# A change to a kernel

A Trainium2 kernel in raw Bass. Each change is traced through the code before it is run; then its result is given, and at the end why.

## The inputs

From the reference program:

~~~python
D_MODEL = 1024
BATCH = 1
SEQ = 512
DEPTH = 1
HEAD_DIM = 64
MOBA_HEADS = 8
MOBA_BLOCK = 256
MOBA_TOPK = 3
SWA_Q_HEADS = 8
SWA_KV_HEADS = 2
SWA_WINDOW = 128
N_REL_BUCKETS = 32
REL_MAX_DISTANCE = 2048
D_FF = 4 * D_MODEL
Q_CHUNK = 128
NORM_EPS = 1e-6
MOBA_WIDTH = MOBA_HEADS * HEAD_DIM
SWA_Q_WIDTH = SWA_Q_HEADS * HEAD_DIM
SWA_KV_WIDTH = SWA_KV_HEADS * HEAD_DIM
N_ATTN_HEADS = MOBA_HEADS + SWA_Q_HEADS
IN_WIDTH = 3 * MOBA_WIDTH + SWA_Q_WIDTH + 2 * SWA_KV_WIDTH + 2 * D_MODEL
kernel_name = "hybrid_moba_swa_gated_block"
_drawn_inputs = setup_inputs
def setup_inputs(seed: int = 0) -> dict:
    key = jax.random.key(seed)
    ks = jax.random.split(key, 20)
    f32 = jnp.float32
    nrm = lambda k, shape, s: jax.random.normal(k, shape, f32) * s
    return {
        "x": nrm(ks[0], (BATCH, SEQ, D_MODEL), 1.0),
        "rel_bias": nrm(ks[1], (N_REL_BUCKETS, N_ATTN_HEADS), 0.5),
        "g_mix": 1.0 + nrm(ks[2], (DEPTH, D_MODEL), 0.02),
        "w_in": nrm(ks[3], (DEPTH, D_MODEL, IN_WIDTH), D_MODEL ** -0.5),
        "b_gate": nrm(ks[4], (DEPTH, 2 * D_MODEL), 0.02),
        "q_norm_a": 1.0 + nrm(ks[5], (DEPTH, HEAD_DIM), 0.02),
        "k_norm_a": 1.0 + nrm(ks[6], (DEPTH, HEAD_DIM), 0.02),
        "q_norm_b": 1.0 + nrm(ks[7], (DEPTH, HEAD_DIM), 0.02),
        "k_norm_b": 1.0 + nrm(ks[8], (DEPTH, HEAD_DIM), 0.02),
        "sinks": nrm(ks[9], (DEPTH, SWA_Q_HEADS), 0.5),
        "w_branch_a": nrm(ks[10], (DEPTH, MOBA_WIDTH, D_MODEL), MOBA_WIDTH ** -0.5),
        "w_branch_b": nrm(ks[11], (DEPTH, SWA_Q_WIDTH, D_MODEL), SWA_Q_WIDTH ** -0.5),
        "w_out": nrm(ks[12], (DEPTH, D_MODEL, D_MODEL), D_MODEL ** -0.5),
        "g_ffn": 1.0 + nrm(ks[13], (DEPTH, D_MODEL), 0.02),
        "w_ff1": nrm(ks[14], (DEPTH, D_MODEL, D_FF), D_MODEL ** -0.5),
        "w_ff2": nrm(ks[15], (DEPTH, D_FF, D_MODEL), D_FF ** -0.5),
    }
def setup_inputs(seed=0):
    import zlib
    import numpy as np
    out = dict(_drawn_inputs(seed))
    spreads = {}
    factors = {'g_mix': 8.0,
     'b_gate': 8.0,
     'q_norm_a': 8.0,
     'k_norm_a': 8.0,
     'q_norm_b': 8.0,
     'k_norm_b': 8.0,
     'sinks': 29.841,
     'g_ffn': 8.669}
    for name, (base, spread) in spreads.items():
        noise = np.random.default_rng([zlib.crc32(name.encode()), seed]).standard_normal(out[name].shape)
        drawn = base * np.exp(spread * noise) if base else spread * noise
        out[name] = __import__('jax').numpy.asarray(drawn.astype(out[name].dtype))
    for name, factor in factors.items():
        out[name] = (out[name] * factor).astype(out[name].dtype)
    return out
~~~

## The kernel

This version passes the check below. Parts that the changes do not touch are left out, as marked.

~~~python
import numpy as np
import concourse.bass as bass
from concourse import mybir
from contextlib import ExitStack
D, S, HD, DFF = 1024, 512, 64, 4096
P = 128
KT = D // P
QT = S // P
NBUCKET, MAXDIST, WINDOW = 32, 2048, 128
# ... lines 10 to 16 stand in the diff
G_OUT = G_BRANCH + N_BRANCH
G_FF = G_OUT + N_OUT
CHUNKS = 4
PER_CHUNK = 16
N_SLABS = G_FF + CHUNKS * PER_CHUNK
LATE = G_BRANCH + 2
LOOP_FROM = LATE + 2
RAW, WS = 4, 2
# ... lines 25 to 39 stand in the diff
    ctx = ExitStack()
    with ctx:
        def sb(name, shape, dt):
            return ctx.enter_context(nc.sbuf_tensor(name, shape, dt))
        def sem(name):
            return ctx.enter_context(nc.semaphore(name))
        w_raw = sb("w_raw", [P, RAW, D], F32)
        w_hi, w_lo = sb("w_hi", [P, WS, D], R), sb("w_lo", [P, WS, D], R)
        x_hi, x_lo = sb("x_hi", [P, KT, S], R), sb("x_lo", [P, KT, S], R)
        qk_hi, qk_lo = sb("qk_hi", [P, 13, S], R), sb("qk_lo", [P, 13, S], R)
        v_parts = sb("v_parts", [P, 5, QT, 4, HD], R)
        store = sb("store", [P, 16, S], F32)
        pt_hi, pt_lo = sb("pt_hi", [P, QT, S], R), sb("pt_lo", [P, QT, S], R)
        y_both = sb("y_both", [P, S], F32)
        probs = sb("probs", [P, 4, S], F32)
        bias_m = sb("bias_m", [P, 4, S], F32)
        r_all = sb("r_all", [P, S], F32)
        ident = sb("ident", [P, P], F32)
        ones = sb("ones", [P, 1], F32)
        head_ones = pt_lo[:, 1, 0:P]
        par = sb("par", [P, N_PAR], F32)
        softmax = sb("softmax", [P, 3, 8], F32)
        neg, den, rec = (softmax[:, j, :] for j in range(3))
        bank = [ctx.enter_context(nc.psum_tensor(f"bank{i}", [P, 512], F32)) for i in range(8)]
        xsq = [store[:, j, :] for j in (8, 9, 10, 11)]
# ... lines 65 to 73 stand in the diff
        tabw = probs[0:NBUCKET + 1, 2, 0:NH]
        tmp_a, tmp_b = probs[:, 0, :], probs[:, 1, :]
        arrived = [sem(f"slab_arrived{i}") for i in range(RAW)]
        x_arrived = [sem(f"x_arrived{i}") for i in range(KT)]
        par_arrived = sem("par_arrived")
        tab_arrived = sem("tab_arrived")
# ... lines 80 to 82 left out
        const_ready, ident_ready = sem("const_ready"), sem("ident_ready")
        par_ready = sem("par_ready")
        w_hi_ready, w_lo_ready = sem("w_hi_ready"), sem("w_lo_ready")
        slab_done = sem("slab_done")
# ... lines 87 to 92 left out
        ms_done, ms_ready, r_root_ready, r_ready = (sem(n) for n in ("ms_done", "ms_ready", "r_root_ready", "r_ready"))
        tab_done, tab_copied = sem("tab_done"), sem("tab_copied")
        pre_ready, pre_v_ready = sem("pre_ready"), sem("pre_v_ready")
        sq_ready, ss_done, ss_read = sem("sq_ready"), sem("ss_done"), sem("ss_read")
        sq_lo_ready = sem("sq_lo_ready")
        root_ready, fix_ready = sem("root_ready"), sem("fix_ready")
        qk_hi_ready, qk_lo_ready = sem("qk_hi_ready"), sem("qk_lo_ready")
        vt_done, v_hi_ready, v_lo_ready = sem("vt_done"), sem("v_hi_ready"), sem("v_lo_ready")
# ... lines 101 to 109 left out
        x2_arrived = [sem(f"x2_arrived{i}") for i in range(KT)]
# ... lines 111 to 117 left out
        def qk_count(slab):
            return sum(kind != "v" for kind in QKV_KIND[:slab])
        def v_count(slab):
            return sum(kind == "v" for kind in QKV_KIND[:slab])
# ... lines 122 to 128 stand in the diff
        HEADS = [slice(0, HD), slice(HD, P)]
        def units(step):
            p, qt = step // QT, QT - 1 - step % QT
            return [(2 * step + e, 2 * p + e, e, qt) for e in range(2)]
# ... lines 133 to 138 left out
        def branch_banks(n):
            return (bank[3], bank[1]) if n % 2 else (bank[0], bank[4])
# ... lines 141 to 147 left out
        def _(sp):
# ... lines 149 to 159 left out
            def load_rest(g):
                sp.dma_start(w_raw[:, g, FIRST * P:D], slabs[g][:, FIRST * P:D]).then_inc(arrived[g], 16)
            def load_bias(i):
# ... lines 163 to 166 left out
                at, n = (T_B, 2 * P) if i < 8 else (T_A, S)
                src = bass.AP(tensor=tab_dram.tensor, offset=i * N_TAB + at, ap=[[1, P], [1, n]])
                sp.dma_start(bias_m[:, i % 4, 0:n], src).then_inc(bias_arrived[i % 4], 16)
            sp.dma_start(par[:, :], params).then_inc(par_arrived, 16)
            for k in range(KT):
                sp.dma_start(store[:, k, :], x_t[k]).then_inc(x_arrived[k], 16)
                if k == 0:
                    load_first(0)
                if k == 1:
                    load_rest(0)
            load_first(1)
            load_rest(1)
# ... lines 179 to 188 stand in the diff
                    load_bias(g - G_GATE - 3)
                    load_bias(g - G_GATE - 2)
                if G_BRANCH + 6 <= g < G_OUT + 6:
                    n = g - G_BRANCH - 6
                    sp.wait_ge(acc_read, read(G_BRANCH + n))
                    sp.dma_start(store[:, n, :], x_t[n]).then_inc(x2_arrived[n], 16)
# ... lines 195 to 202 left out
            for n in range(KT - 1):
                sp.wait_ge(out_ready, n + 1)
                sp.dma_start(out[n], store[:, 8 + n, :]).then_inc(out_stored, 16)
            for h, part in enumerate(HALF_TOKENS):
                sp.wait_ge(out_ready, KT + h)
                sp.dma_start(out[KT - 1][:, part], store[:, 8 + KT - 1, part]).then_inc(out_stored, 16)
            sp.wait_ge(out_stored, 16 * (KT + 1))
        @block.gpsimd
        def _(pool):
# ... lines 212 to 215 left out
            def split_lo(g, count):
                pool.wait_ge(w_hi_ready, count)
                pool.tensor_tensor(w_lo[:, g % WS, :], w_raw[:, g % RAW, :],
                                   w_hi[:, g % WS, :].bitcast(F32), ALU.subtract).then_inc(w_lo_ready, 1)
            for g in range(2):
                pool.wait_ge(w_hi_ready, 2 * g + 2)
                for k in range(FIRST, KT, FIRST):
                    part = slice(P * k, P * (k + FIRST))
                    pool.tensor_tensor(w_lo[:, g, part], w_raw[:, g, part], w_hi[:, g, part].bitcast(F32),
                                       ALU.subtract).then_inc(w_lo_ready if g and k + FIRST == KT else rest_ready, 1)
            def qk_split_lo(g):
                t, n = QKV_TILE[g], qk_count(g)
                pool.wait_ge(qk_hi_ready, n + 1)
                pool.tensor_tensor(qk_lo[:, t, :], pre[n % 2], qk_hi[:, t, :].bitcast(F32),
                                   ALU.subtract).then_inc(qk_lo_ready, 1)
            def normalise(step):
                for u, i, e, qt in units(step):
                    n = P * key_tiles(i, qt)[1]
                    pool.wait_ge(rec_ready, step + 1)
                    pool.tensor_scalar(probs[:, u % 4, 0:n], probs[:, u % 4, 0:n], rec[:, u % 8:u % 8 + 1], 1.0,
                                       ALU.mult, ALU.mult).then_inc(probs_ready, 1)
            def y_lo(p):
                pool.wait_ge(y_hi_ready, p + 1)
                pool.tensor_tensor(qk_lo[:, y_tile(p), :], y_both[:, :], qk_hi[:, y_tile(p), :].bitcast(F32),
# ... lines 240 to 248 stand in the diff
                if step >= 3 and step % 2:
                    s = G_GATE + 2 + (step - 3) // 2
                    split_lo(s, s + 3)
                if step >= 8 and step % 4 == 0:
# ... lines 253 to 259 left out
        def _(act):
            def split_hi(g, c=None):
                at = 0 if c is None else c * PER_CHUNK
                act.wait_ge(arrived[g % RAW], 16 * (g // RAW + 1) + (0 if c is None else c * (16 * PER_CHUNK // RAW)))
                if g >= WS:
                    act.wait_ge(slab_done, at + (g - WS + 1))
                act.activation(w_hi[:, g % WS, :], w_raw[:, g % RAW, :], ACT.Copy).then_inc(w_hi_ready, 1)
            def hi_part(g, part, loaded):
                act.wait_ge(loaded, 16)
                act.activation(w_hi[:, g, part], w_raw[:, g, part], ACT.Copy).then_inc(w_hi_ready, 1)
            act.preload_act_table_set("natural_log_exp_and_others")
            act.wait_ge(par_arrived, 16)
            for k in range(KT):
                if k == 1:
                    hi_part(0, slice(0, FIRST * P), first_arrived[0])
                if k == 2:
                    hi_part(0, slice(FIRST * P, D), arrived[0])
                act.wait_ge(x_arrived[k], 16)
                act.activation(x_hi[:, k, :], store[:, k, :], ACT.Copy,
                               scale=par[:, C_MIX + k:C_MIX + k + 1]).then_inc(x_hi_ready, 1)
            hi_part(1, slice(0, FIRST * P), first_arrived[1])
            hi_part(1, slice(FIRST * P, D), arrived[1])
            for k in range(KT):
                if k == 3:
                    split_hi(2)
                if k > 4:
# ... lines 286 to 299 stand in the diff
                act.activation(out_, out_, ACT.Exp, scale=-0.5).then_inc(ready, 1)
# ... lines 301 to 352 stand in the diff
                    if i < 8:
                        if u >= 4:
                            act.wait_ge(pt_done, u - 3)
                        act.activation(probs[:, u % 4, n:n + 1], par[:, C_SINK + i:C_SINK + i + 1],
                                       ACT.Copy).then_inc(sink_ready, 1)
# ... lines 358 to 363 left out
            def probs_t_hi(step):
                for u, i, e, qt in units(step):
                    nk = key_tiles(i, qt)[1]
                    act.wait_ge(pt_done, u + 1)
                    act.activation(pt_hi[:, u % 4, 0:P * nk], bank[5 + e][:, 0:P * nk], ACT.Copy).then_inc(pt_hi_ready, 1)
            def gate(n):
                for j in (n, 8 + n):
                    act.wait_ge(acc_read, read(G_GATE + j))
                    act.activation(store[:, j, :], store[:, j, :], ACT.Sigmoid,
                                   bias=par[:, C_BGATE + j:C_BGATE + j + 1]).then_inc(gate_ready, 1)
            def y_parts(p):
                for i in (2 * p, 2 * p + 1):
# ... lines 376 to 378 left out
                    act.activation(y_part(i), y_bank(i % 2)[HD:P, :], ACT.Copy).then_inc(y_part_ready, 1)
            def y_hi(p):
                act.wait_ge(y_sum_ready, 2 * p + 2)
                act.activation(qk_hi[:, y_tile(p), :], y_both[:, :], ACT.Copy).then_inc(y_hi_ready, 1)
            act.wait_ge(par_ready, 3)
# ... lines 384 to 390 stand in the diff
                    split_hi(G_GATE + 2 + (step - 2) // 2)
                if step >= 6 and step % 4 == 2:
                    y_parts(step // 4 - 1)
                if step >= 6 and step % 4 == 3:
                    y_hi(step // 4 - 1)
                if 0 < step < STEPS:
# ... lines 397 to 399 left out
            y_parts(NH // 2 - 1)
            y_hi(NH // 2 - 1)
            for n in range(N_BRANCH):
# ... lines 403 to 406 left out
                act.activation(x_hi[:, n, :], tmp_a, ACT.Copy).then_inc(m_hi_ready, 1)
            for n in range(N_OUT):
                act.wait_ge(acc_read, read(G_OUT + n))
                act.activation(qk_hi[:, n, :], store[:, n, :], ACT.Copy,
                               scale=par[:, C_FFN + n:C_FFN + n + 1]).then_inc(x1_hi_ready, 1)
# ... lines 412 to 414 left out
                act.activation((tmp_a, tmp_b)[n % 2] if n else r_all[:, :], store[:, n, :],
                               ACT.Square).then_inc(x1sq_ready, 1)
            def up(j, c, last=False):
                g = G_FF + j
                at = c * PER_CHUNK
                act.wait_ge(slab_done, at + (g + 1))
                act.activation(tmp_a, bank[g % 2][:, :], ACT.Relu).then_inc(relu_ready, 1)
# ... lines 422 to 426 left out
                act.activation(x_hi[:, j, :], tmp_b, ACT.Copy).then_inc(u_hi_ready, 1)
# ... lines 428 to 438 left out
        def _(dve):
            dve.memset(ones[:, :], 1.0 / D).then_inc(const_ready, 1)
# ... lines 441 to 444 left out
            last.then_inc(const_ready, 1)
            dve.memset(tabw[NBUCKET:NBUCKET + 1, :], MASK).then_inc(const_ready, 1)
            dve.wait_ge(par_arrived, 16)
            for a in (1, 3):
                col = par[:, C_NORM + a:C_NORM + a + 1]
                dve.tensor_scalar(col, col, HD ** -0.5, None, ALU.mult).then_inc(par_ready, 1)
            sinks = par[:, C_SINK:C_SINK + 8]
            dve.tensor_scalar(sinks, sinks, -1.0, None, ALU.mult).then_inc(par_ready, 1)
            def split_first(g):
                part = slice(0, FIRST * P)
                dve.wait_ge(w_hi_ready, 2 * g + 1)
                dve.tensor_tensor(w_lo[:, g, part], w_raw[:, g, part], w_hi[:, g, part].bitcast(F32),
                                  ALU.subtract).then_inc(first_ready, 1)
            for k in range(KT):
# ... lines 459 to 461 left out
                dve.scalar_tensor_tensor(out=x_lo[:, k, :], in0=store[:, k, :],
                                         scalar=par[:, C_MIX + k:C_MIX + k + 1],
                                         in1=x_hi[:, k, :].bitcast(F32), op0=ALU.mult,
                                         op1=ALU.subtract).then_inc(x_lo_ready, 1)
            split_first(1)
            for k in range(1, KT):
# ... lines 468 to 470 left out
                dve.tensor_tensor(x_sum, x_sum, xsq[k % 4], ALU.add).then_inc(xsum_ready, 1)
            def refine(out_, root_, square, x, ready, count):
                dve.scalar_tensor_tensor(out=out_, in0=square, scalar=-0.5, in1=x, op0=ALU.mult,
                                         op1=ALU.mult).then_inc(ready, 1)
                dve.wait_ge(ready, count - 1)
# ... lines 476 to 553 stand in the diff
                if qt == QT - 1:
                    dve.wait_ge(bias_arrived[i % 4], 16 * (i // 4 + 1))
                if u >= 4:
                    dve.wait_ge(pt_done, u - 3)
                dve.tensor_tensor_reduce(
                    out=probs[:, u % 4, 0:n], in0=bank[3 + e][:, 0:n], in1=bias_m[:, i % 4, 0:n],
                    scale=-1.0, scalar=par[:, C_SINK + i:C_SINK + i + 1] if i < 8 else 3e38,
                    op0=ALU.add, op1=ALU.min, accum_out=neg[:, u % 8:u % 8 + 1]).then_inc(max_ready, 1)
# ... lines 562 to 565 left out
            def probs_t_lo(u, i, e, qt):
                n = P * key_tiles(i, qt)[1]
                dve.wait_ge(pt_hi_ready, u + 1)
                dve.tensor_tensor(pt_lo[:, u % 4, 0:n], bank[5 + e][:, 0:n], pt_hi[:, u % 4, 0:n].bitcast(F32),
                                  ALU.subtract).then_inc(pt_lo_ready, 1)
            def gate_scale(j):
                dve.wait_ge(slab_done, G_GATE + j + 1)
                dve.tensor_tensor(store[:, j, :], bank[j % 2][:, :], r_all[:, :],
                                  ALU.mult).then_inc(acc_read, 1)
            def y_sums(p):
                for i in (2 * p, 2 * p + 1):
# ... lines 577 to 579 left out
                    dve.tensor_tensor(y_both[HEADS[i % 2], :], y_bank(i % 2)[0:HD, :], y_part(i),
                                      ALU.add).then_inc(y_sum_ready, 1)
            def y_lo(p):
                dve.wait_ge(y_hi_ready, p + 1)
                dve.tensor_tensor(qk_lo[:, y_tile(p), :], y_both[:, :], qk_hi[:, y_tile(p), :].bitcast(F32),
                                  ALU.subtract).then_inc(y_lo_ready, 1)
            dve.wait_ge(par_ready, 3)
# ... lines 587 to 602 left out
            for n in range(N_BRANCH):
                g = G_BRANCH + n
                dve.wait_ge(slab_done, g + 1)
# ... lines 606 to 608 left out
                dve.tensor_tensor(tmp_a, branch_banks(n)[1][:, :], store[:, n, :],
                                  ALU.mult).then_inc(part_ready, 1)
                dve.tensor_tensor(tmp_b, branch_banks(n)[0][:, :], store[:, 8 + n, :],
                                  ALU.mult).then_inc(acc_read, 1)
                if g + 2 == LATE:
                    dve.wait_ge(w_hi_ready, LATE + 3)
                    dve.wait_ge(w_lo_ready, LATE - 1)
                    dve.tensor_tensor(w_lo[:, LATE % WS, :], w_raw[:, LATE % RAW, :],
                                      w_hi[:, LATE % WS, :].bitcast(F32), ALU.subtract).then_inc(w_lo_ready, 1)
                dve.wait_ge(part_ready, n + 1)
                dve.wait_ge(acc_read, read(g))
                dve.tensor_tensor(tmp_a, tmp_a, tmp_b, ALU.add).then_inc(m_ready, 1)
                dve.wait_ge(m_hi_ready, n + 1)
                dve.tensor_tensor(x_lo[:, n, :], tmp_a, x_hi[:, n, :].bitcast(F32),
                                  ALU.subtract).then_inc(m_lo_ready, 1)
            for n in range(N_OUT):
                g = G_OUT + n
                dve.wait_ge(slab_done, g + 1)
                dve.wait_ge(x2_arrived[n], 16)
                dve.tensor_tensor(store[:, n, :], bank[5 + n % 2][:, :], store[:, n, :],
                                  ALU.add).then_inc(acc_read, 1)
                dve.memset(store[:, 8 + n, :], 0.0)
                dve.wait_ge(x1_hi_ready, n + 1)
                dve.scalar_tensor_tensor(out=qk_lo[:, n, :], in0=store[:, n, :],
                                         scalar=par[:, C_FFN + n:C_FFN + n + 1],
                                         in1=qk_hi[:, n, :].bitcast(F32), op0=ALU.mult,
                                         op1=ALU.subtract).then_inc(x1_lo_ready, 1)
                if n:
# ... lines 637 to 639 left out
                    dve.tensor_tensor(r_all[:, :], r_all[:, :], (tmp_a, tmp_b)[n % 2],
                                      ALU.add).then_inc(x1sum_ready, 1)
            def up(j, c):
# ... lines 643 to 646 left out
                dve.tensor_tensor(tmp_b, tmp_a, tmp_a, ALU.mult).then_inc(acc_read, 1)
                dve.wait_ge(u_hi_ready, c * 8 + (j + 1))
                dve.tensor_tensor(x_lo[:, j, :], tmp_b, x_hi[:, j, :].bitcast(F32),
                                  ALU.subtract).then_inc(u_lo_ready, 1)
            with dve.Fori(0, CHUNKS - 1) as c:
                for j in range(8):
                    up(j, c)
                for n in range(8):
                    g = G_FF + 8 + n
                    dve.wait_ge(slab_done, c * PER_CHUNK + (g + 1))
                    dve.tensor_tensor(store[:, 8 + n, :], bank[g % 2][:, :], store[:, 8 + n, :],
                                      ALU.add).then_inc(acc_read, 1)
            dve.wait_ge(ms2_done, 1)
            dve.tensor_scalar(r_all[:, :], bank[6][:, :], EPS, None, ALU.add).then_inc(ms2_ready, 1)
            dve.wait_ge(ms2_ready, 1)
            dve.reciprocal(r_all[:, :], r_all[:, :]).then_inc(r2_ready, 1)
            for j in range(8):
                up(j, CHUNKS - 1)
            for n in range(8):
# ... lines 666 to 668 left out
                dve.tensor_tensor(o, o, r_all[:, :], ALU.mult).then_inc(scaled_ready, 1)
                dve.wait_ge(scaled_ready, n + 1)
                dve.tensor_tensor(o, o, store[:, n, :], ALU.add).then_inc(rest_sum_ready, 1)
                dve.wait_ge(rest_sum_ready, n + 1)
                for h, part in enumerate(HALF_TOKENS if n == 7 else [slice(0, S)]):
                    if n < 7 or h:
                        dve.wait_ge(slab_done, g + 1)
# ... lines 676 to 679 left out
                    dve.tensor_tensor(tmp_a[:, part], bank[2 if h else g % 2][:, part], r_all[:, part],
                                      ALU.mult).then_inc(acc_read, 1)
                    dve.wait_ge(acc_read, read(g) + h)
                    dve.tensor_tensor(o[:, part], tmp_a[:, part], o[:, part], ALU.add).then_inc(out_ready, 1)
        @block.tensor
        def _(pe):
# ... lines 686 to 693 left out
            def weight(g, kt):
                c = slice(P * kt, P * kt + P)
                return w_hi[:, g % WS, c], w_lo[:, g % WS, c]
            def slab_part(g, acc, moving, kts, start=True, stop=True):
                return products(acc[:, :], [weight(g, kt) + moving(kt) for kt in kts], start, stop)
            def from_x(kt):
                return x_hi[:, kt, :], x_lo[:, kt, :]
            def from_qk(kt):
                return qk_hi[:, kt, :], qk_lo[:, kt, :]
            def head_norm_sum(g):
                n = qk_count(g)
                pe.wait_ge(sq_lo_ready, n + 1)
# ... lines 706 to 730 stand in the diff
            for _ in range(WARM_UP):
# ... lines 732 to 747 stand in the diff
                            pe.wait_ge(first_ready, g + 1)
                        elif g and kt >= KT - FIRST:
                            pe.wait_ge(w_lo_ready, 1)
                        else:
                            pe.wait_ge(rest_ready, N_REST * g + kt // FIRST)
# ... lines 753 to 773 stand in the diff
                    pe.wait_ge(max_ready, 2 * step)
                for a in range(3):
                    for u, i, e, qt in units(step):
                        k0, nk = key_tiles(i, qt)
                        q = (qk_lo if a == 1 else qk_hi)[HEADS[e], q_tile(i), P * qt:P * qt + P]
                        k = (qk_lo if a == 2 else qk_hi)[HEADS[e], k_tile(i), P * k0:P * (k0 + nk)]
                        last = pe.matmul(bank[3 + e][:, 0:P * nk], q, k, start=(a == 0), stop=(a == 2))
# ... lines 781 to 791 left out
            def values(step):
                for u, i, e, qt in units(step):
# ... lines 794 to 799 left out
                    for j in range(nk):
# ... lines 801 to 804 left out
                        last = pe.matmul(y_bank(e)[0:HD, qs], v_parts[:, v, k0 + j, 2 * e, :], pt_lo[:, u % 4, part],
# ... lines 806 to 808 left out
            def gate_part(j, kts, stop):
                g = G_GATE + j
                if kts[0] == 0:
                    pe.wait_ge(w_lo_ready, g)
                    if j < 2:
                        qkv_read(g - 3)
                    else:
                        pe.wait_ge(acc_read, read(g - 2))
# ... lines 817 to 824 stand in the diff
                kts = [0, 1, 2, 3] if step % 2 == 0 else [4, 5, 6, 7]
                gate_part(step // 2, kts, step % 2 == 1)
# ... lines 827 to 834 stand in the diff
                if kts[0] == 0:
                    pe.wait_ge(w_lo_ready, g)
                    if n == 0:
                        pe.wait_ge(acc_read, read(g - 2))
                    elif n == 1:
                        pe.wait_ge(max_ready, 2 * STEPS)
                    else:
                        pe.wait_ge(acc_read, read(g - 2))
                slab_part(g, branch_banks(n)[0], lambda kt: from_qk(Y_B + kt), kts, kts[0] == 0, kts[-1] == 3)
            def branch_a(n, kts):
                last = slab_part(G_BRANCH + n, branch_banks(n)[1], lambda kt: from_qk(Y_A + kt - 4), kts,
                                 kts[0] == 4, kts[-1] == 7)
                if kts[-1] == 7:
                    last.then_inc(slab_done, 1)
# ... lines 849 to 852 left out
            pe.wait_ge(max_ready, 2 * STEPS)
            pe.wait_ge(y_lo_ready, NH // 2 - 1)
# ... lines 855 to 859 left out
            pe.wait_ge(y_lo_ready, NH // 2)
# ... lines 861 to 865 left out
            for n in range(N_OUT):
# ... lines 867 to 870 left out
                for kt in range(KT):
                    if n == 0:
                        pe.wait_ge(m_lo_ready, kt + 1)
                    last = slab_part(g, bank[5 + n % 2], from_x, [kt], kt == 0, kt == KT - 1)
                last.then_inc(slab_done, 1)
            def feed_forward(c, last_chunk=False):
                at = c * PER_CHUNK
                for j in range(8):
# ... lines 879 to 881 left out
                    for kt in range(KT):
                        if j == 0:
                            pe.wait_ge(x1_lo_ready, kt + 1)
                        last = slab_part(g, bank[g % 2], from_qk, [kt], kt == 0, kt == KT - 1)
                    last.then_inc(slab_done, 1)
                for n in range(8):
# ... lines 888 to 896 left out
                    for kt in range(KT):
                        if n == 0:
                            pe.wait_ge(u_lo_ready, c * 8 + (kt + 1))
                        last = slab_part(g, bank[g % 2], from_x, [kt], kt == 0, kt == KT - 1)
                    last.then_inc(slab_done, 1)
# ... lines 902 to 904 left out
            mean_square(r_all[:, :], bank[6]).then_inc(ms2_done, 1)
# ... lines 906 to 913 left out
def distance_onehot():
    hot = np.zeros((NBUCKET + 1, N_TAB), np.float32)
# ... lines 916 to 920 left out
def as_slabs(w):
    n = w.shape[1] // P
    return w.reshape(KT, P, n, P).transpose(2, 1, 0, 3).reshape(n, P, D)
def kernel(**inputs):
    import concourse.bacc as bacc
    from concourse.bass_utils import run_bass_kernel_spmd
    a = {k: np.asarray(v) for k, v in inputs.items()}
    order_b = [t + 4 * e for t in range(4) for e in range(2)]
    w_in = a["w_in"][0]
    wa = 8 * HD
    at = np.cumsum([0, wa, wa, wa, wa, 2 * HD, 2 * HD, D])
    qa, ka, va, qb, kb, vb, ga, gb = (w_in[:, i:j] for i, j in zip(at, [*at[1:], w_in.shape[1]]))
# ... lines 933 to 939 stand in the diff
    ff2 = np.stack([as_slabs(w) for w in a["w_ff2"][0].reshape(CHUNKS, D, D)])
    slabs = np.concatenate([as_slabs(w_qkv), as_slabs(w_branch), as_slabs(a["w_out"][0]),
                            np.concatenate([ff1, ff2], axis=1).reshape(CHUNKS * PER_CHUNK, P, D)])
    def columns(v):
        return v.reshape(-1, P).T
    def twice(v):
        return np.tile(v.reshape(-1, 1), (2, 1))
    params = np.concatenate(
        [columns(a["g_mix"]), columns(a["g_ffn"]), columns(a["b_gate"]), twice(a["k_norm_b"]),
         twice(a["q_norm_b"]), twice(a["k_norm_a"]), twice(a["q_norm_a"]),
         np.tile(a["sinks"].reshape(1, 8)[:, order_b], (P, 1))], axis=1)
# ... lines 951 to 964 left out
~~~

## The check

Each version is built for the chip and then run in the instruction-level simulator with its race detector on. The run must end, and the outputs must be finite and agree with the reference within bounds. A version can fail by a data race, a semaphore race, a deadlock, NaN or inf, wrong values, a read of memory that it has not written, or a refusal by the build. The simulator fills memory that was never written with NaN and refuses most reads of bytes that still belong to an earlier tile. The race detector takes semaphore waits and drains, with what follows from them, as order. Queue order serves between TensorE's matmuls and transposes, except in the row-tile case below; on another engine it does not order a compute instruction's write after an earlier compute instruction's read, whatever the distance. It also counts as data races, when nothing orders them, two engines on one PSUM bank and 32-partition quadrant, reads included; two matmuls from different row tiles of one tiling mode into one bank and quadrant; and two Pool instructions in which different Q7 cores both read or both write the same 16 partitions, the cores being counted from each operand's start partition. A wait on an engine's compute instruction covers its earlier compute instructions. Most reads of SBUF or PSUM bytes last written under another tensor's name are refused, padding included.

## Change 1, to the kernel above

~~~diff
--- before.py
+++ after.py
@@ -10,7 +10,6 @@
 EPS = 1e-6
 MASK = -1e30
 NH = 16
-KV_B, V_B = 0, 5
 N_QKV, N_GATE, N_BRANCH, N_OUT = 18, 16, 8, 8
 G_GATE = N_QKV
 G_BRANCH = G_GATE + N_GATE
@@ -25,15 +24,15 @@
 FIRST = 2
 N_REST = KT // FIRST - 1
 WARM_UP = 10
-QKV_KIND = ["k", "q", "q", "q", "q", "v"] + ["k", "q"] * 4 + ["v"] * 4
-QKV_TILE = [0, 1, 2, 3, 4, 0] + [5, 9, 6, 10, 7, 11, 8, 12] + [1, 2, 3, 4]
-K_SLAB = {t: g for g, t in enumerate(QKV_TILE) if QKV_KIND[g] == "k"}
+QKV_KIND = ["k", "q", "q", "v", "q", "v", "q", "v"] + ["k", "q"] * 4 + ["v"] * 2
+QKV_TILE = [0, 1, 2, 0, 3, 1, 4, 2] + [5, 9, 6, 10, 7, 11, 8, 12] + [3, 4]
+FIRST_A = 8
 Y_B, Y_A = 1, 9
 C_MIX, C_FFN, C_BGATE, C_NORM, C_SINK, N_PAR = 0, 8, 16, 32, 36, 44
 T_A, T_B, N_TAB = 0, 640, 1024
 STEPS = 4 * NH // 2
 def norm_column(slab):
-    return C_NORM + (0 if slab < V_B else 2) + (QKV_KIND[slab] == "q")
+    return C_NORM + (0 if slab < FIRST_A else 2) + (QKV_KIND[slab] == "q")
 def build(nc, x_t, slabs, params, table, onehot, tab_dram, out):
     F32, R = mybir.dt.float32, mybir.dt.float32r
     ALU, ACT = mybir.AluOpType, mybir.ActivationFunctionType
@@ -65,9 +64,11 @@
         x_sum = store[:, 12, :]
         r_inv_sq = store[:, 11, :]
         r_root, r_root_sq = store[:, 6, :], store[:, 10, :]
-        sq, mean_sq, root, root_sq, fix = (store[:, j, :] for j in (14, 15, 8, 7, 9))
+        sq, mean_sq = [store[:, j, :] for j in (14, 3)], [store[:, j, :] for j in (15, 0)]
+        root, root_sq = [store[:, j, :] for j in (8, 1)], [store[:, j, :] for j in (7, 2)]
+        fix = store[:, 9, :]
         pre = [store[:, 13, :], store[:, 5, :]]
-        sq_hi, sq_lo = pt_hi[:, 0, :], pt_lo[:, 0, :]
+        sq_hi, sq_lo = [pt_hi[:, j, :] for j in (0, 1)], [pt_lo[:, j, :] for j in (0, 2)]
         pre_v = store[:, 10, :]
         tab = bias_m[0:NH, 0:2, :].rearrange("p a n -> p (a n)")
         hot = probs[0:NBUCKET + 1, 0:2, :].rearrange("p a n -> p (a n)")
@@ -122,7 +123,9 @@
         def read(g):
             return g - N_QKV + 1
         def acc(g):
-            return bank[{3: 5, 4: 6, 5: 7}.get(g, g % 3)]
+            return bank[(0, 1, 2, 6, 7)[g % 5]]
+        def is_v(g):
+            return QKV_KIND[g] == "v"
         N_QK, N_V = qk_count(N_QKV), v_count(N_QKV)
         def key_tiles(i, qt):
             return QT - 1 - qt, min(2, qt + 1) if i < 8 else qt + 1
@@ -179,10 +182,10 @@
             sp.dma_start(hot, onehot).then_inc(tab_arrived, 16)
             sp.dma_start(tabw[0:NBUCKET, :], table).then_inc(tab_arrived, 16)
             for g in range(2, G_FF):
-                if g == 14:
+                if g == 16:
                     sp.wait_ge(tab_copied, 2)
                     sp.dma_start(tab_dram, tab).then_inc(tab_stored, 16)
-                if g == 16:
+                if g == 17:
                     for i in range(4):
                         load_bias(i)
                 if g >= G_GATE + 7 and (g - G_GATE - 3) % 2 == 0 and g - G_GATE - 3 < NH:
@@ -240,9 +243,9 @@
                                    ALU.subtract).then_inc(y_lo_ready, 1)
             for s in range(2, G_GATE + 2):
                 split_lo(s, s + 3)
-                g = s - 4 if s <= V_B + 3 else s - 3
-                if 0 <= g < N_QKV and QKV_KIND[g] != "v":
-                    qk_split_lo(g)
+                for g in {5: (0, 1), 6: (2,)}.get(s, (s - 4,) if s > 6 else ()):
+                    if not is_v(g):
+                        qk_split_lo(g)
             for step in range(STEPS + 1):
                 if step >= 1:
                     normalise(step - 1)
@@ -286,14 +289,12 @@
                     act.wait_ge(xsum_ready, k - 4)
                 act.activation(xsq[k % 4] if k else x_sum, store[:, k, :], ACT.Square).then_inc(xsq_ready, 1)
             def qkv_square(g):
-                if QKV_KIND[g] != "v":
-                    n = qk_count(g)
-                    act.wait_ge(slab_done, g + 1)
-                    if n:
-                        act.wait_ge(sq_lo_ready, n)
-                        act.wait_ge(ss_done, n)
-                    act.activation(sq_hi, acc(g)[:, :], ACT.Square).then_inc(sq_ready, 1)
-                    act.activation(sq, acc(g)[:, :], ACT.Square).then_inc(sq_ready, 1)
+                n = qk_count(g)
+                act.wait_ge(slab_done, g + 1)
+                if n >= 2:
+                    act.wait_ge(ss_done, n - 1)
+                act.activation(sq_hi[n % 2], acc(g)[:, :], ACT.Square).then_inc(sq_ready, 1)
+                act.activation(sq[n % 2], acc(g)[:, :], ACT.Square).then_inc(sq_ready, 1)
             def power(out_, square, in_, ready, count):
                 act.activation(out_, in_, ACT.Ln).then_inc(ready, 1)
                 act.wait_ge(ready, count - 2)
@@ -301,52 +302,44 @@
                 act.wait_ge(ready, count - 1)
                 act.activation(square, out_, ACT.Square).then_inc(ready, 1)
             def qkv_hi(g):
-                t = QKV_TILE[g]
-                if QKV_KIND[g] != "v":
-                    act.wait_ge(pre_ready, qk_count(g) + 1)
-                    n = qk_count(g) % 2
-                    act.activation(qk_hi[:, t, :], pre[n], ACT.Copy).then_inc(qk_hi_ready, 1)
-                else:
-                    act.wait_ge(vt_done, v_count(g) + 1)
-                    act.activation(v_parts[:, t, :, 0::2, :],
-                                   bank[5][:, :].rearrange("p (t e d) -> p t e d", t=QT, e=2),
-                                   ACT.Copy).then_inc(v_hi_ready, 1)
+                n, t = qk_count(g), QKV_TILE[g]
+                act.wait_ge(pre_ready, n + 1)
+                act.activation(qk_hi[:, t, :], pre[n % 2], ACT.Copy).then_inc(qk_hi_ready, 1)
+            def v_hi(g):
+                act.wait_ge(vt_done, v_count(g) + 1)
+                act.activation(v_parts[:, QKV_TILE[g], :, 0::2, :],
+                               bank[5][:, :].rearrange("p (t e d) -> p t e d", t=QT, e=2),
+                               ACT.Copy).then_inc(v_hi_ready, 1)
             def qkv_root(g):
-                if QKV_KIND[g] != "v":
-                    n = qk_count(g)
-                    act.wait_ge(ss_read, n + 1)
-                    if n:
-                        act.wait_ge(fix_ready, 2 * n)
-                    power(root, root_sq, mean_sq, root_ready, 3 * n + 3)
-            for g in range(N_QKV):
-                if g and QKV_KIND[g - 1] == "v":
-                    qkv_hi(g - 1)
-                if g == 1:
-                    split_hi(3)
+                n = qk_count(g)
+                act.wait_ge(ss_read, n + 1)
+                if n >= 2:
+                    act.wait_ge(fix_ready, 2 * (n - 1))
+                power(root[n % 2], root_sq[n % 2], mean_sq[n % 2], root_ready, 3 * n + 3)
+            split_hi(3)
+            qkv_square(0)
+            qkv_square(1)
+            for g in range(2, N_QKV):
+                split_hi(g + 2)
+                if not is_v(g):
+                    qkv_square(g)
                 if g == 2:
-                    qkv_square(3)
-                elif g not in (3, 4, 7):
-                    qkv_square(g)
-                if g in (2, 3, 5):
-                    split_hi(g + 3)
+                    qkv_root(0)
+                    qkv_root(1)
                 if g == 3:
-                    qkv_square(4)
-                if g > 6:
-                    split_hi(g + 2)
-                if g == 1:
-                    qkv_root(0)
-                    split_hi(4)
-                    qkv_square(2)
-                if g == 4:
+                    qkv_hi(0)
+                    qkv_hi(1)
+                if g >= 4 and not is_v(g - 2):
+                    qkv_hi(g - 2)
+                if g >= 6 and is_v(g - 1):
+                    v_hi(g - 1)
+                if g == 5:
+                    v_hi(3)
+                if g >= 3 and not is_v(g - 1):
+                    qkv_root(g - 1)
+                if g == 3:
                     act.wait_ge(ms_ready, 1)
                     power(r_root, r_root_sq, r_inv_sq, r_root_ready, 3)
-                    split_hi(7)
-                if g and QKV_KIND[g - 1] != "v":
-                    qkv_hi(g - 1)
-                if g == 6:
-                    qkv_square(7)
-                if g:
-                    qkv_root(g)
             def exps(step):
                 for u, i, e, qt in units(step):
                     n = P * key_tiles(i, qt)[1]
@@ -384,7 +377,7 @@
             for step in range(STEPS + 2):
                 if step == 0:
                     exps(0)
-                    qkv_hi(N_QKV - 1)
+                    v_hi(N_QKV - 1)
                 if step >= 2:
                     probs_t_hi(step - 2)
                 if step >= 2 and step % 2 == 0:
@@ -476,78 +469,81 @@
                 dve.scalar_tensor_tensor(out=out_, in0=out_, scalar=1.5, in1=root_, op0=ALU.add,
                                          op1=ALU.mult).then_inc(ready, 1)
             def qk_split_squares(g):
-                if QKV_KIND[g] != "v":
-                    n = qk_count(g)
-                    dve.wait_ge(sq_ready, 2 * n + 2)
-                    if n:
-                        dve.wait_ge(ss_done, n)
-                    dve.tensor_tensor(sq_lo, sq, sq_hi.bitcast(F32), ALU.subtract).then_inc(sq_lo_ready, 1)
+                n = qk_count(g)
+                dve.wait_ge(sq_ready, 2 * n + 2)
+                if n >= 2:
+                    dve.wait_ge(ss_done, n - 1)
+                dve.tensor_tensor(sq_lo[n % 2], sq[n % 2], sq_hi[n % 2].bitcast(F32),
+                                  ALU.subtract).then_inc(sq_lo_ready, 1)
+            def x_mean_square():
+                dve.wait_ge(ms_done, 1)
+                dve.tensor_scalar(r_inv_sq, bank[5][:, :], EPS, None, ALU.add).then_inc(ms_ready, 1)
+                dve.wait_ge(ms_ready, 1)
             def qk_mean(g):
-                if QKV_KIND[g] != "v":
-                    n = qk_count(g)
-                    dve.wait_ge(ss_done, n + 1)
-                    if n == 0:
-                        dve.wait_ge(ms_done, 1)
-                        dve.tensor_scalar(r_inv_sq, bank[6][:, :], EPS, None, ALU.add).then_inc(ms_ready, 1)
-                        dve.wait_ge(ms_ready, 1)
-                    else:
-                        dve.wait_ge(fix_ready, 2 * n)
-                    dve.scalar_tensor_tensor(out=mean_sq, in0=r_inv_sq, scalar=EPS, in1=bank[3 + n % 2][:, :],
-                                             op0=ALU.mult, op1=ALU.add).then_inc(ss_read, 1)
-            def qk_refine(g):
-                if QKV_KIND[g] != "v":
-                    n = qk_count(g)
-                    dve.wait_ge(root_ready, 3 * n + 3)
-                    if n:
-                        dve.wait_ge(pre_ready, n)
-                    refine(fix, root, root_sq, mean_sq, fix_ready, 2 * n + 2)
+                n = qk_count(g)
+                dve.wait_ge(ss_done, n + 1)
+                if n >= 2:
+                    dve.wait_ge(fix_ready, 2 * (n - 1))
+                dve.scalar_tensor_tensor(out=mean_sq[n % 2], in0=r_inv_sq, scalar=EPS, in1=bank[3 + n % 2][:, :],
+                                         op0=ALU.mult, op1=ALU.add).then_inc(ss_read, 1)
             def qk_norm(g):
-                if QKV_KIND[g] != "v":
-                    n = qk_count(g)
-                    dve.wait_ge(fix_ready, 2 * n + 2)
-                    if n >= 2:
-                        dve.wait_ge(qk_lo_ready, n - 1)
-                    dve.wait_ge(par_ready, 2)
-                    c = norm_column(g)
-                    to = pre[n % 2][:, ::-1] if QKV_KIND[g] == "k" else pre[n % 2]
-                    dve.scalar_tensor_tensor(out=to, in0=acc(g)[:, :], scalar=par[:, c:c + 1],
-                                             in1=fix, op0=ALU.mult, op1=ALU.mult).then_inc(pre_ready, 1)
+                n = qk_count(g)
+                dve.wait_ge(root_ready, 3 * n + 3)
+                if n:
+                    dve.wait_ge(pre_ready, n)
+                refine(fix, root[n % 2], root_sq[n % 2], mean_sq[n % 2], fix_ready, 2 * n + 2)
+                dve.wait_ge(fix_ready, 2 * n + 2)
+                if n >= 2:
+                    dve.wait_ge(qk_lo_ready, n - 1)
+                dve.wait_ge(par_ready, 2)
+                c = norm_column(g)
+                to = pre[n % 2][:, ::-1] if QKV_KIND[g] == "k" else pre[n % 2]
+                dve.scalar_tensor_tensor(out=to, in0=acc(g)[:, :], scalar=par[:, c:c + 1],
+                                         in1=fix, op0=ALU.mult, op1=ALU.mult).then_inc(pre_ready, 1)
             def v_scale(g):
-                if QKV_KIND[g] == "v":
-                    n = v_count(g)
-                    dve.wait_ge(slab_done, g + 1)
-                    dve.wait_ge(r_ready, 2)
-                    if n:
-                        dve.wait_ge(v_lo_ready, n)
-                    dve.tensor_tensor(pre_v[:, ::-1], acc(g)[:, :], r_all[:, :], ALU.mult).then_inc(pre_v_ready, 1)
+                n = v_count(g)
+                dve.wait_ge(slab_done, g + 1)
+                dve.wait_ge(r_ready, 2)
+                if n:
+                    dve.wait_ge(vt_done, n)
+                dve.tensor_tensor(pre_v[:, ::-1], acc(g)[:, :], r_all[:, :], ALU.mult).then_inc(pre_v_ready, 1)
             def v_split_lo(g):
-                if QKV_KIND[g] == "v":
-                    t = QKV_TILE[g]
-                    dve.wait_ge(v_hi_ready, v_count(g) + 1)
-                    dve.tensor_tensor(v_parts[:, t, :, 1::2, :],
-                                      bank[5][:, :].rearrange("p (t e d) -> p t e d", t=QT, e=2),
-                                      v_parts[:, t, :, 0::2, :].bitcast(F32),
-                                      ALU.subtract).then_inc(v_lo_ready, 1)
-            for g in range(N_QKV):
-                if g and QKV_KIND[g - 1] == "v":
-                    v_split_lo(g - 1)
-                v_scale(g)
-                early = g <= 4 or g == 7
-                if not early:
-                    qk_refine(g - 1)
-                qk_split_squares(g)
-                if g and early:
-                    qk_refine(g - 1)
-                if g:
-                    qk_norm(g - 1)
-                qk_mean(g)
-                if g == V_B - 1:
+                t = QKV_TILE[g]
+                dve.wait_ge(v_hi_ready, v_count(g) + 1)
+                dve.tensor_tensor(v_parts[:, t, :, 1::2, :],
+                                  bank[5][:, :].rearrange("p (t e d) -> p t e d", t=QT, e=2),
+                                  v_parts[:, t, :, 0::2, :].bitcast(F32),
+                                  ALU.subtract).then_inc(v_lo_ready, 1)
+            def table_half(h):
+                dve.wait_ge(tab_done, h + 1)
+                dve.tensor_copy(tab[:, S * h:S * h + S], bank[5][0:NH, :]).then_inc(tab_copied, 1)
+            qk_split_squares(0)
+            qk_split_squares(1)
+            x_mean_square()
+            qk_mean(0)
+            qk_mean(1)
+            for g in range(2, N_QKV):
+                if g == 4:
                     dve.wait_ge(r_root_ready, 3)
                     refine(r_all[:, :], r_root, r_root_sq, r_inv_sq, r_ready, 2)
-                if g == 9:
-                    dve.wait_ge(tab_done, 1)
-                    dve.tensor_copy(tab[:, 0:S], bank[7][0:NH, :]).then_inc(tab_copied, 1)
-                    dve.tensor_copy(tab[:, S:N_TAB], bank[6][0:NH, :]).then_inc(tab_copied, 1)
+                    v_scale(3)
+                if not is_v(g):
+                    qk_split_squares(g)
+                elif g > 3:
+                    v_scale(g)
+                if g == 2:
+                    qk_norm(0)
+                    qk_norm(1)
+                if g == 5:
+                    v_split_lo(3)
+                if g >= 6 and is_v(g - 1):
+                    v_split_lo(g - 1)
+                if g >= 3 and not is_v(g - 1):
+                    qk_norm(g - 1)
+                if not is_v(g):
+                    qk_mean(g)
+                if g in (10, 11):
+                    table_half(g - 10)
             def scores_max(u, i, e, qt):
                 n = P * key_tiles(i, qt)[1]
                 dve.wait_ge(scores_done, u + 1)
@@ -706,25 +702,35 @@
                 if n >= 2:
                     pe.wait_ge(ss_read, n - 1)
                 o = bank[3 + n % 2][:, :]
-                pe.matmul(o, head_ones, sq_hi, start=True, stop=False)
-                pe.matmul(o, head_ones, sq_lo, start=False, stop=True).then_inc(ss_done, 1)
+                pe.matmul(o, head_ones, sq_hi[n % 2], start=True, stop=False)
+                pe.matmul(o, head_ones, sq_lo[n % 2], start=False, stop=True).then_inc(ss_done, 1)
             def v_transpose(g):
                 pe.wait_ge(pre_v_ready, v_count(g) + 1)
                 if v_count(g):
                     pe.wait_ge(v_lo_ready, v_count(g))
+                else:
+                    pe.wait_ge(ms_ready, 1)
                 for t in range(QT):
                     last = pe.transpose(bank[5][:, P * t:P * t + P], pre_v[:, P * t:P * t + P], ident[:, :])
                 last.then_inc(vt_done, 1)
             def after(g):
-                if QKV_KIND[g] == "v":
+                if is_v(g):
                     v_transpose(g)
                 else:
                     head_norm_sum(g)
             def qkv_read(g):
-                if QKV_KIND[g] == "v":
+                if is_v(g):
                     pe.wait_ge(pre_v_ready, v_count(g) + 1)
                 else:
                     pe.wait_ge(pre_ready, qk_count(g) + 1)
+            def table_product(h):
+                if h:
+                    pe.wait_ge(tab_copied, 1)
+                else:
+                    pe.wait_ge(tab_arrived, 32)
+                    pe.wait_ge(const_ready, 3)
+                    pe.wait_ge(v_lo_ready, v_count(8))
+                pe.matmul(bank[5][0:NH, :], tabw, hot[:, S * h:S * h + S], start=True, stop=True).then_inc(tab_done, 1)
             def mean_square(total, out_):
                 return pe.matmul(out_[:, :], ones[:, :].to_broadcast([P, P]), total, start=True, stop=True)
             pe.wait_ge(const_ready, 1)
@@ -732,16 +738,13 @@
                 pe.matmul(bank[7][:, 0:P], ones[:, :].to_broadcast([P, P]), ones[:, :].to_broadcast([P, P]), start=True, stop=True)
             pe.wait_ge(const_ready, 3)
             pe.wait_ge(ident_ready, 2)
-            AFTER = {2: 7, 3: 6, 4: 5, 5: 6, 6: 7, 7: 7, 8: 5, 9: 4, 10: 4, 11: 4, 12: 4, 13: 4, 14: 4}
+            AFTER = {(3, 0): 0, (3, 2): 1, (3, 6): 2, (5, 4): 3, (5, 5): 4}
+            AFTER.update({(g, 5): g - 1 for g in range(6, N_QKV)})
             for g in range(N_QKV):
                 if g > 1:
                     pe.wait_ge(w_lo_ready, g)
-                if g > 8:
-                    qkv_read(g - 3)
-                elif g > 5:
-                    qkv_read(g - 6)
-                if g == 4:
-                    pe.wait_ge(ms_ready, 1)
+                if g >= 5:
+                    qkv_read(g - 5)
                 for kt in range(KT):
                     if g < 2:
                         if kt < FIRST:
@@ -753,21 +756,15 @@
                     if g == 0:
                         pe.wait_ge(x_lo_ready, kt + 1)
                     last = slab_part(g, acc(g), from_x, [kt], kt == 0, kt == KT - 1)
-                    if g == 2 and kt == 2:
+                    if (g, kt) == (2, KT - 1):
                         pe.wait_ge(xsum_ready, KT - 1)
-                        mean_square(x_sum, bank[6]).then_inc(ms_done, 1)
-                        after(0)
-                    if g == 8 and kt == 6:
-                        pe.wait_ge(tab_arrived, 32)
-                        qkv_read(4)
-                        qkv_read(5)
-                        pe.matmul(bank[7][0:NH, :], tabw, hot[:, 0:S], start=True, stop=True)
-                        pe.matmul(bank[6][0:NH, :], tabw, hot[:, S:N_TAB], start=True,
-                                  stop=True).then_inc(tab_done, 1)
-                    if g == V_B + 1 and kt == 5:
-                        qkv_read(3)
-                    if g >= 2 and kt == AFTER.get(g, 3 if QKV_KIND[g - 1] != "v" else 5):
-                        after(g - 1)
+                        mean_square(x_sum, bank[5]).then_inc(ms_done, 1)
+                    if (g, kt) in AFTER:
+                        if AFTER[g, kt] == N_QKV - 2:
+                            pe.wait_ge(tab_copied, 2)
+                        after(AFTER[g, kt])
+                    if (g, kt) in ((10, 2), (11, 2)):
+                        table_product(g - 10)
                 last.then_inc(slab_done, 1)
             def scores(step):
                 if step:
@@ -817,8 +814,15 @@
                 last = slab_part(g, bank[j % 2], from_x, kts, kts[0] == 0, stop)
                 if stop:
                     last.then_inc(slab_done, 1)
-            pe.wait_ge(qk_lo_ready, N_QK)
+            pe.wait_ge(qk_lo_ready, qk_count(FIRST_A))
+            pe.wait_ge(ss_read, N_QK)
             for step in range(STEPS):
+                if step == 2:
+                    pe.wait_ge(pre_ready, N_QK)
+                    pe.wait_ge(pre_v_ready, N_V)
+                    pe.wait_ge(v_lo_ready, N_V)
+                if step == STEPS // 2:
+                    pe.wait_ge(qk_lo_ready, N_QK)
                 if step >= 2:
                     probs_transpose(step - 2)
                 scores(step)
@@ -827,8 +831,6 @@
                 if step == 0:
                     after(N_QKV - 1)
                 if step >= 2:
-                    if step == 2:
-                        pe.wait_ge(v_lo_ready, N_V)
                     values(step - 2)
             def branch_b(n, kts=(0, 1, 2, 3)):
                 g = G_BRANCH + n
@@ -933,7 +935,9 @@
     qb = qb.reshape(D, 8, HD)[:, order_b].reshape(D, wa)
     ka, qa = ka.reshape(D, 4, P), qa.reshape(D, 4, P)
     kq = [t[:, p] for p in range(4) for t in (ka, qa)]
-    w_qkv = np.concatenate([kb, qb, vb, *kq, va, ga, gb], axis=1)
+    qb, va = qb.reshape(D, 4, P), va.reshape(D, 4, P)
+    w_qkv = np.concatenate([kb, qb[:, 0], qb[:, 1], vb, qb[:, 2], va[:, 0], qb[:, 3], va[:, 1], *kq,
+                            va[:, 2], va[:, 3], ga, gb], axis=1)
     branch_b = a["w_branch_b"][0].reshape(8, HD, D)[order_b].reshape(wa, D)
     w_branch = np.concatenate([branch_b, a["w_branch_a"][0]], axis=0)
     ff1 = as_slabs(a["w_ff1"][0]).reshape(CHUNKS, 8, P, D)
~~~

### Trace

1. The diff, hunk by hunk.
- Constants: KV_B and V_B go. QKV_KIND becomes k q q v q v q v, (k q)x4, v v. `FIRST_A = 8` picks the norm column.
- Scratch: sq, mean_sq, root, root_sq become pairs over store slots 14/3, 15/0, 8/1, 7/2. sq_hi uses pt_hi 0/1 and sq_lo uses pt_lo 0/2.
- acc(g) becomes banks 0,1,2,6,7 by g%5.
- SP: the table store moves to g==16 and the bias loads to g==17.
- Pool: new schedule for qk_split_lo.
- ACT: square/root/hi loops are rewritten, with depth two.
- DVE: x_mean_square on bank5, a merged qk_norm, and table_half(h) on bank5 at g 10 and 11.
- PE: new AFTER map, `qkv_read(g - 5)`, table_product(h) at (10,2) and (11,2), and mean square into bank5.
- PE steps: the waits are spread over steps 0, 2 and 16.
- Host: w_qkv columns are reordered.

2. Does the column order match QKV_KIND? The concat is kb, qb0, qb1, vb, qb2, va0, qb3, va1, k/q x4, va2, va3. Tiles 0,1,2,0,3,1,4,2,... agree, and slabs 8 to 15 take the A norms. The order is consistent.

3. New slots overlay the x tiles. Is store[3] (sq[1]) free at qkv_square(1)? The ACT square of x tile 3 is covered by `act.wait_ge(xsum_ready, k - 4)` at k=7: three sums are done, and the third consumed square 3. DVE's x_lo reads are covered by slab_done, since PE waited for x_lo_ready up to 8. mean_sq[1]=store[0], root[1]=store[1] and root_sq[1]=store[2] are written after ms_done, behind `pe.wait_ge(xsum_ready, KT - 1)`. These are clean.

4. Pair reuse at n. sq and sq_hi wait for ss_done n-1, so the sum of n-2 has finished. mean_sq and root wait for fix_ready 2(n-1), which covers both refine steps of n-2. fix waits for pre_ready n. pre waits for qk_lo_ready n-1. Banks 3/4 wait for ss_read n-1. For n=2 these values are 1, 2, 2, 1, 1, and all cover the right predecessor.

5. acc banks: slab 5 reuses bank0 behind qkv_read(0), i.e. pre_ready 1. That follows ACT's two squares through root_ready. A V slab is read by DVE only, and pre_v_ready covers it. Closed.

6. Do the first trips run?
- PE reaches (2,7) and sends ms_done once the xsum waits are met.
- DVE has done qk_split_squares(0) and (1), reads bank5, then in qk_mean(0) waits for ss_done 1.
- PE (3,0) issues after(0) and (3,2) issues after(1). Slab 3 needs w_hi(3), from `split_hi(3)` at slab_done 2.
- DVE g=2 then supplies sq_lo 3, which (3,6) needs. ACT square(2) needs ss_done 1, already there.
- DVE's qk_norm(2) needs qk_lo_ready 1, from Pool at s=5 after split_lo(5). That needs ACT split_hi(5), slab_done 4, and PE finishes slab 3 without it.
- (5,4) needs pre_v_ready 1, given by v_scale(3) at the top of DVE g=4. (5,5) needs sq_lo 4, next on DVE.
- (6,5) needs v_lo_ready 1, from DVE g=5, where v_scale(5) needs slab_done 6, vt_done 1 and r_ready 2, which v_scale(3) has already waited for.
The start flows.

7. Bank5's order: ms (ms_ready 1), V transposes 3, 5 and 7 (each behind v_lo_ready), then table_product(0) at (10,2) behind v_lo_ready v_count(8)=3. The last of those V splits is DVE v_split_lo(7) at g=8, before any DVE wait on slab 10. table_product(0) can issue, given SP's table loads.

8. Middle trip: who frees bank5 for table_product(1)? On PE at (11,2), `if h: pe.wait_ge(tab_copied, 1)`. The printed increment of tab_copied is in table_half, called by DVE at `if g in (10, 11): table_half(g - 10)`. In trip g=10 the DVE order is: qk_split_squares(10), qk_norm(9), then `if not is_v(g): qk_mean(g)`, and only then table_half(0).

9. What does qk_mean(10) need? QKV_KIND[10] is "k". Non-V slabs before 10 are 0,1,2,4,6,8,9, so qk_count(10)=7. `dve.wait_ge(ss_done, n + 1)` therefore wants 8. head_norm_sum supplies ss_done: slab 0 gives 1, 1 gives 2, 2 gives 3, 4 gives 4, 6 gives 5, 8 gives 6, 9 gives 7, 10 gives 8.

10. Where is head_norm_sum(10) issued? `AFTER.update({(g, 5): g - 1 for g in range(6, N_QKV)})` puts it at (11,5). after(9) sits at (10,5) and gives only 7. PE's stream at slab 11 is kt 0, 1, 2, then table_product(1) with its wait for tab_copied 1, then kt 3, 4, 5, then after(10).

11. The cycle is closed. PE at (11,2) waits for tab_copied 1. DVE issues that copy only after qk_mean(10), which waits for ss_done 8. PE issues the matmul that posts 8 only at (11,5), behind its own wait. PE's LDWEIGHTS pull-ahead does not help: the Trainium skill's TensorE page says matmuls stay in program order, and the wait blocks the ones behind it. Could DVE already be past it? No, since ss_done is exactly 7 then. Another increment of tab_copied would be needed, and SP's `sp.wait_ge(tab_copied, 2)` at slab 16 matches exactly two table_half calls.

12. Could PE be blocked earlier in slab 11 or in 10? Slab 10 needs qkv_read(5), pre_v_ready 2, already given. (10,5) needs sq_lo for slab 9, from DVE g=9 after qk_mean(8), whose sum is at (9,5). Slab 11 needs qkv_read(6), also given. SP loads through slab 15 before its wait. So the engines do arrive at the blocked point.

13. Other places. (12,5) and later follow the same pattern with no cross wait. v_transpose(16) is guarded by tab_copied 2. With qk_lo_ready N_QK moved to step 16, pre[1]=store[5] is overwritten by gate_scale(5). That follows w_lo_ready waits of slab 20 and up, which cover Pool's qk_split_lo(15) at s=19. No fault there.

14. Weighing. No race was found in the code executed before slab 11. The hang holds on every schedule, because it follows from program order on two queues and fixed counts. The forecast is that PE and DVE wait on each other at slab 11, as a deadlock.

Verdict before the run: it deadlocks (chance of passing: 3 in 100).

### Result

The version deadlocked.

~~~text
DeadlockException: Deadlock detected!
simulate(): machine quiescent with 40 timeline(s) still parked — deadlock:
  core 0 I-1914: parked on SemWait { wait: SyncWait { sync_type: semaphore, id: 144, ant_name: Some("ss_done"), wait_mode: sem_ge_imm, wait_value: Some(8), wait_reg: None }, receive_overhead_ns: 11 }
  core 0 I-3248: parked on SemWait { wait: SyncWait { sync_type: semaphore, id: 140, ant_name: Some("tab_copied"), wait_mode: sem_ge_imm, wait_value: Some(1), wait_reg: None }, receive_overhead_ns: 29 }
  core 0 I-427: parked on SemWait { wait: SyncWait { sync_type: semaphore, id: 123, ant_name: Some("w_hi_ready"), wait_mode: sem_ge_imm, wait_value: Some(16), wait_reg: None }, receive_overhead_ns: 35 }
[cut]
~~~

## Trying a fix

Step 11 of the trace found this fault. The parked wait of I-1914, `ss_done` 8, is the one in `qk_mean(10)`; that of I-3248, `tab_copied` 1, is the one in `table_product(1)`. The `w_hi_ready` 16 wait is likely a follower; the list is cut. Copying the first half before `qk_mean(10)` breaks the cycle.

~~~diff
--- before.py
+++ after.py
@@ -541,8 +541,8 @@
                 if g >= 3 and not is_v(g - 1):
                     qk_norm(g - 1)
+                if g in (10, 11):
+                    table_half(g - 10)
                 if not is_v(g):
                     qk_mean(g)
-                if g in (10, 11):
-                    table_half(g - 10)
             def scores_max(u, i, e, qt):
                 n = P * key_tiles(i, qt)[1]
~~~

`table_half(0)` now needs only `tab_done` 1, posted at (10, 2), and the `qk_norm(9)` before it needs the sum from (10, 5). Neither lies behind the wait at (11, 2). `table_half(1)` waits for the product that this copy releases. Bank 5 keeps its guards, `tab_copied` 1 and 2, and no count changes. The remaining risk is a fault after slab 11 that the deadlock hid, above all in left-out lines of the step loop. Chance of passing: 85 in 100.

The patched version passed the check.

The pass confirms the forecast: with the first copy ahead of `qk_mean(10)`, both queues get through slab 11, and no hidden fault showed. The patch cures the deadlock; the patched version was not run on a chip. It keeps the whole change and gives up only the freedom to issue `qk_mean(11)` before the second copy. Moving `table_product(1)` behind `after(10)` at (11, 5) would also mend it, untested.

## Why change 1 failed

The deciding rule comes from the code: each engine's stream runs in order, so a wait must not stand ahead of an instruction that its own release depends on.

Before the change, the two table products went to banks 7 and 6 back to back, with no wait for a copy between them. DVE's copies could then follow `qk_mean` safely. Sharing bank 5 made the second product wait for the first copy.

A chip would hang too (not run): the semaphore waits are unsatisfiable, and the Trainium skill's page on debugging hangs lists that as a cause.

The trace in hindsight. The trace's forecast was right and the cause is the real one. Steps 8 to 11 decided it, and they hold. Step 7 is false at "V transposes 3, 5 and 7 (each behind v_lo_ready)": for slab 3 `v_count(g)` is 0, so its transpose waits on `pe.wait_ge(ms_ready, 1)`, while those of slabs 5 and 7 wait for `v_lo_ready` 1 and 2. The finding does not rest on it. Step 12's claim that the engines arrive at the blocked point is settled by the parked waits. In the patched version the checker found no race or deadlock at the places that steps 3 to 5 and 13 look at; the pass does not test their reasoning. The trace named no second fault.

To carry over. When a shared buffer, such as a PSUM bank, gets a new write, copy, write handshake between two engines, list for each copy every wait ahead of it in its own engine's stream. Then check that no increment that meets one of those waits depends, directly or through another engine, on an instruction behind the wait that needs the copy.
